# A change to a kernel

A Trainium2 kernel in raw Bass. Each change is traced through the code before it is run; then its result is given, and at the end why.

## The inputs

From the reference program:

~~~python
D_MODEL = 2048
BATCH = 1
SEQ = 512
DEPTH = 1
GRID_W = 64
HEAD_DIM = 128
MIX_WIDTH = D_MODEL
NA_WIDTH = MIX_WIDTH // 2
DA_WIDTH = MIX_WIDTH - NA_WIDTH
NA_HEADS = NA_WIDTH // HEAD_DIM
DA_HEADS = DA_WIDTH // HEAD_DIM
DA_QK_DIM = HEAD_DIM // 2
NA_WIN_ROWS_MAX = 8
NA_WIN_COLS = 16
T5_BUCKETS = 32
T5_MAX_DIST = 128
D_FF = -(-8 * D_MODEL // (3 * 256)) * 256
Q_BLOCK = 128
EPS = 1e-6
PROJ_WIDTH = 3 * NA_WIDTH + 2 * DA_HEADS * 2 * DA_QK_DIM + DA_WIDTH
kernel_name = "hybrid_na_diffattn_adaln_block"
_drawn_inputs = setup_inputs
def setup_inputs(seed: int = 0) -> dict:
    key = jax.random.key(seed)
    ks = jax.random.split(key, 20)
    f32 = jnp.float32
    D = D_MODEL
    nrm = lambda k, shape, s: jax.random.normal(k, shape, f32) * s
    return {
        "x": nrm(ks[0], (BATCH, SEQ, D), 1.0),
        "c": nrm(ks[1], (BATCH, D), 1.0),
        "w_ada": nrm(ks[2], (DEPTH, D, 6 * D), 0.5 * D ** -0.5),
        "b_ada": nrm(ks[3], (DEPTH, 6 * D), 0.01),
        "norm1_g": 1.0 + nrm(ks[4], (DEPTH, D), 0.02),
        "w_in": nrm(ks[5], (DEPTH, D, PROJ_WIDTH), D ** -0.5),
        "na_rpb": nrm(ks[6], (DEPTH, NA_HEADS, 2 * NA_WIN_ROWS_MAX - 1, 2 * NA_WIN_COLS - 1), 0.5),
        "na_out_g": 1.0 + nrm(ks[7], (DEPTH, NA_WIDTH), 0.02),
        "da_lambda": nrm(ks[8], (DEPTH, 4, DA_QK_DIM), 0.1),
        "da_subln_g": 1.0 + nrm(ks[9], (DEPTH, HEAD_DIM), 0.02),
        "t5_table": nrm(ks[10], (T5_BUCKETS, DA_HEADS), 0.5),
        "w_out": nrm(ks[11], (DEPTH, MIX_WIDTH, D), MIX_WIDTH ** -0.5),
        "norm2_g": 1.0 + nrm(ks[12], (DEPTH, D), 0.02),
        "w_gate": nrm(ks[13], (DEPTH, D, D_FF), D ** -0.5),
        "w_up": nrm(ks[14], (DEPTH, D, D_FF), D ** -0.5),
        "w_down": nrm(ks[15], (DEPTH, D_FF, D), D_FF ** -0.5),
        "final_g": 1.0 + nrm(ks[16], (D,), 0.02),
    }
def setup_inputs(seed=0):
    import zlib
    import numpy as np
    out = dict(_drawn_inputs(seed))
    spreads = {}
    factors = {'b_ada': 3.978,
     'norm1_g': 8.0,
     'na_out_g': 8.0,
     'da_lambda': 5.745,
     'da_subln_g': 8.0,
     't5_table': 2.825,
     'norm2_g': 8.0,
     'final_g': 2.906}
    for name, (base, spread) in spreads.items():
        noise = np.random.default_rng([zlib.crc32(name.encode()), seed]).standard_normal(out[name].shape)
        drawn = base * np.exp(spread * noise) if base else spread * noise
        out[name] = __import__('jax').numpy.asarray(drawn.astype(out[name].dtype))
    for name, factor in factors.items():
        out[name] = (out[name] * factor).astype(out[name].dtype)
    return out
~~~

## The kernel

This version passes the check below. Parts that the changes do not touch are left out, as marked.

~~~python
import math
from contextlib import ExitStack
import numpy as np
import concourse.bass as bass
from concourse import mybir
from concourse.alu_op_type import AluOpType as ALU
F32 = mybir.dt.float32
F32R = mybir.dt.float32r
ACT = mybir.ActivationFunctionType
AX = mybir.AxisListType
P = 128
D = 2048
S = 512
KT = D // P
QB = S // P
NH = 16
NAH = 8
GW = 64
WIN = 16
RR, RC = 15, 31
FF = 5632
FT = FF // P
CH = 4
FC = FT // CH
HALF = KT // 2
PW = HALF * P
DK = (6, 5)
EPS = 1e-6
LAM_INIT = 0.8 - 0.6 * math.exp(-0.3 * 0)
BIG = 1e30
LAG = 1
BW = 2 * (NAH - 1) * GW
RAW_A, RAW_B = 6, 4
FIRST = 2
KA, KB = 8, 5
NK = KA + KB
HEAD0 = KT + 2 * KB
WO0 = 6 * NH
assert HEAD0 + 4 * NK == 6 * NK
AO = 8
ADA = {"na4": (6, -6), "da4": (2, 48 - 2 * (NAH + 1)), "da6": (8, 56 - 8 * NK)}
ADA_O = 72
MIX_POOL = 12
MLP0 = WO0 + 2 * KT
CP = 4 * FC + 2 * KT
PAD = 64
def bucket_starts():
    n = np.arange(S)
    large = 8 + np.floor(2 * np.log2(np.maximum(n, 1) / 8) + 1e-9).astype(int)
    b = np.where(n < 8, n, np.minimum(large, 15))
    return [int(np.argmax(b == t)) for t in range(16)] + [S]
def layer(nc, x, c, w_ada, b_ada, norm1_g, w_first, w_in, rpb, na_g, lam_p, sub_g, t5, w_out, norm2_g, w_gu, w_down,
          final_g, out):
    ctx = ExitStack()
    with ctx:
        def sb(name, cols, dt=F32, parts=P):
            return ctx.enter_context(nc.sbuf_tensor(name, [parts, cols], dt))
        def sem(name):
            return ctx.enter_context(nc.semaphore(name))
        def bank(name):
            return ctx.enter_context(nc.psum_tensor(name, [P, S], F32))
        H_hi = sb("H_hi", KT * S, F32R)
        H_lo = sb("H_lo", KT * S, F32R)
        x_at = (nc.sbuf_base + 31) // 32 * 32
        X = sb("X", KT * S)
# ... lines 66 to 71 left out
        sq = sb("sq", 2 * S)
        sqacc = sb("sqacc", S)
        root = sb("root", S)
        rstd = sb("rstd", S)
        ones = sb("ones", P)
# ... lines 77 to 81 left out
        gn1, gn2, gfin = sb("gn1", KT), sb("gn2", KT), sb("gfin", KT)
# ... lines 83 to 89 left out
        LINE = 128
# ... lines 91 to 104 left out
        PT = [[split_att[:, S * (2 * i + w):S * (2 * i + w + 1)] for w in range(2)] for i in range(2)]
# ... lines 106 to 115 left out
        rpb_d = nc.dram_tensor("rpb_d", [2 * PAD + NAH * RR * RC], F32, kind="Internal")
        t5_d = nc.dram_tensor("t5_d", [NAH, 1024], F32, kind="Internal")
        keys_d = nc.dram_tensor("keys_d", [NK, P, S], F32, kind="Internal")
# ... lines 119 to 121 left out
        Ob = bank("O")
        Mb = bank("M")
# ... lines 124 to 148 left out
        last_sq, last_added, diag_made, rstd_spread = sem("last_sq"), sem("last_added"), sem("diag_made"), sem("rstd_spread")
        q_high, k_high, v_high, t_high = sem("q_high"), sem("k_high"), sem("v_high"), sem("t_high")
        q_out, k_out, v_out = sem("q_out"), sem("k_out"), sem("v_out")
        scored, biased, exped = sem("scored"), sem("biased"), sem("exped")
        inv_made, lam_part, probs = sem("inv_made"), sem("lam_part"), sem("probs")
        turned, turned_out = sem("turned"), sem("turned_out")
        v_turned, v_ready = sem("v_turned"), sem("v_ready")
        weighed, o_out = sem("weighed"), sem("o_out")
        o_sq, o_sum, o_log, o_rstd = sem("o_sq"), sem("o_sum"), sem("o_log"), sem("o_rstd")
        bias_in, bias_ok, bias_step = sem("bias_in"), sem("bias_ok"), sem("bias_step")
        acc_zero = sem("acc_zero")
        pool_sq, sq_added = sem("pool_sq"), sem("sq_added")
        na_scaled = sem("na_scaled")
        mix_hi, mix_ready, mix_ready_p = sem("mix_hi"), sem("mix_ready"), sem("mix_ready_p")
        x_new = sem("x_new")
        t_made, h2_hi = sem("t_made"), sem("h2_hi")
        mlp_ready = sem("mlp_ready")
        gated, f_made, f_hi = sem("gated"), sem("f_made"), sem("f_hi")
        dve_passed, pool_passed = sem("dve_passed"), sem("pool_passed")
        y_made, y_out = sem("y_made"), sem("y_out")
        def blocks(ap):
            return ap.rearrange("p (q t) -> p q t", t=P)
        def w_parts(slot):
            if slot < 2:
                return W_hi[:, slot * PW:slot * PW + PW], W_lo[:, slot * PW:slot * PW + PW]
            return W2_hi[:, :], W2_lo[:, :]
        def landings(slot, group):
            return 16 * group + 16 * (3, 3, 4, 4, 1 - NK, 1 - NK)[slot]
        SUM_PE = (5, 7, 9, 11, 13, 15)
        SUM_DVE = tuple(k for k in range(KT) if k not in SUM_PE)
        KEY_SLOTS = (0, 1, 4, 5)
        LATE_SLOTS = (2, 3, 0, 1)
        def piece_no(p, w, each):
            return 4 * p + (HEAD0 + w) if each == 4 else 6 * p + w
        def pieces_of(p):
            return 4 if p < NK else 6
        PAIR1 = [(b, k) for k in range(HALF) for b in range(2)]
        PAIR2 = [(0, k) for k in range(HALF, HALF + LAG)]
        for k in range(HALF + LAG, KT - 1):
            PAIR2 += [(0, k), (1, k - LAG)]
        PAIR2 += [(1, k) for k in range(KT - 1 - LAG, KT - 1)] + [(0, KT - 1), (1, KT - 1)]
        PAIR_SRC = (0, 2, 1, 3)
        def wait_before(eng, passed, what, value):
            eng.wait_ge(what, value)
            if not isinstance(value, int):
                eng.sem_inc(passed, 1)
        def backwards(ap):
            return blocks(ap)[:, :, ::-1]
        def ada_of(p, form):
            each, u0 = ADA[form]
            return each * p + u0, each
        def q_scale(kind):
            return float(P) ** -0.5 if kind == "na" else float(P // 2) ** -0.5
        def score_no(a, kind):
            return 4 * a if kind == "na" else 8 * a - 4 * NAH
        block = ctx.enter_context(nc.Block())
        @block.sync
        def _(sp):
            def load(slot, src, cols):
                sp.dma_start(raw[:, slot * PW:slot * PW + cols], src).then_inc(raw_in[slot], 16)
            def load_head(p, w, each):
                piece = w + 2 * (each == 4 and w >= 2)
                if isinstance(p, int) and p < FIRST:
                    half, c0 = piece % 2, (3 * p + piece // 2) * P
                    sp.dma_start(blocks(raw[:, w * PW:w * PW + PW]),
                                 w_first[HALF * half:HALF * half + HALF, :, c0:c0 + P].rearrange("k p c -> p k c"))\
                        .then_inc(raw_in[w], 16)
                    return
                load(w, w_in[bass.ds(6 * p + (piece - 6 * FIRST), 1)].rearrange("a p n -> (a p) n"), PW)
            def load_key(p):
                sp.dma_start(key_land, keys_d.ap()[bass.ds(p, 1)].rearrange("a p n -> (a p) n")).then_inc(key_in, 16)
            def load_ada(half, u):
                sp.dma_start(adar[:, half * 1024:half * 1024 + 1024],
                             w_ada[bass.ds(64 + u, 1)].rearrange("a p n -> (a p) n")).then_inc(ada_in[half], 16)
            def load_mod(i):
                if i >= 4:
                    sp.wait_ge(mod_dot, i - 3)
                row = 2 * KT * (1 - i // KT) + 2 * (i % KT)
                sp.dma_start(mod_rows[i % 4].rearrange("p (j c) -> p j c", j=2),
                             w_ada[row:row + 2].rearrange("j p c -> p j c")).then_inc(mod_in[i % 4], 16)
            def load_keys(k):
                if k >= 4:
                    sp.wait_ge(lo_done, k - 3)
                r0 = KEY_SLOTS[k % 4] * PW
                sp.dma_start(blocks(raw[:, r0:r0 + 2 * P]),
                             w_first[k].rearrange("p (h w c) -> p h w c", h=2, w=3)[:, :, 1, :]).then_inc(keys_in[k % 4], 16)
                c0 = (k % HALF) * P
                rows = w_in[0:6 * (KA - FIRST)].rearrange("(h w) p c -> p h w c", w=6)
                sp.dma_start(blocks(raw[:, r0 + 2 * P:r0 + KA * P]), rows[:, :, 2 + k // HALF, c0:c0 + P])\
                    .then_inc(keys_in[k % 4], 16)
            def load_late(i):
                slot = LATE_SLOTS[i % 4]
                if i in (2, 3):
                    sp.wait_ge(lo_done, KT - 4 + i - 1)
                elif i >= 4:
                    sp.wait_ge(lo_done, KT + i - 3)
                load(slot, w_in[6 * (KA - FIRST + i // 2) + 2 + i % 2], PW)
# ... lines 246 to 264 left out
            def next_head(p, each, v, loads):
                if v < loads:
                    if loads > each and v >= each:
                        sp.wait_ge(k_out, p + 1)
                    else:
                        sp.wait_ge(lo_done, piece_no(p, v, each) + 1)
                    load_head(p + 1, v, loads)
            for w in range(4):
                next_head(0, 4, w, 4)
            for s in range(4):
                sp.wait_ge(key_stored[s], 16 * len(range(s, NK, 4)))
            sp.wait_ge(k_out, 1)
            load_key(1)
            def head_loads(p, form, each, loads):
                u, dots = ada_of(p, form)
                for v in range(max(dots, loads)):
                    next_head(p, each, v, loads)
                    if v == 3 and loads == 4:
                        sp.wait_ge(k_out, p + 1)
                        load_key(p + 1)
                    if v >= dots:
                        continue
                    if not isinstance(p, int) or u + v >= 2:
                        sp.wait_ge(ada_dot, u + (v - 1))
                    load_ada(v % 2, u + v)
# ... lines 290 to 303 left out
            def load_out_ada(i, v):
                sp.dma_start(first[v], w_ada[bass.ds(AO * i + (64 + ADA_O - AO + v), 1)].rearrange("a p n -> (a p) n"))\
                    .then_inc(first_in[v], 16)
# ... lines 307 to 318 left out
                sp.wait_ge(lo_done, MLP0 - 4 + j + 1)
                load(j, w_gu[PAIR_SRC[j]], PW)
            def mlp_loads(cc, f0):
                n0 = CP * cc + MLP0
                with sp.Fori(f0, FC) as f:
                    for j in range(4):
                        sp.wait_ge(lo_done, n0 + 4 * f + (j - 3))
                        load(j, w_gu[bass.ds(cc * (4 * FC) + 4 * f + j, 1)].rearrange("a p n -> (a p) n"), PW)
                with sp.Fori(0, KT // 2) as m:
                    for j in range(4):
                        sp.wait_ge(lo_done, n0 + 4 * m + (4 * FC + j - 3))
                        src = w_down[bass.ds(cc * KT + 2 * m + j // 2, 1)].rearrange("a p n -> (a p) n")
                        k0 = DK[0] * P * (j % 2)
                        load(j, src[:, k0:k0 + DK[j % 2] * P], DK[j % 2] * P)
            mlp_loads(0, 1)
            with sp.Fori(1, CH) as cc:
                mlp_loads(cc, 0)
            for g in range(KT // 2):
                sp.wait_ge(y_made, 2 * g + 2)
                sp.dma_start(out[:, 2 * g * S:2 * (g + 1) * S], X[:, 2 * g * S:2 * (g + 1) * S]).then_inc(y_out, 16)
            sp.wait_ge(y_out, 16 * KT // 2)
        @block.tensor
        def _(pe):
            def tile(bank, w, j, src_hi, src_lo, k, start, stop):
                wh, wl = w[0][:, j * P:j * P + P], w[1][:, j * P:j * P + P]
                xh, xl = src_hi[:, k * S:k * S + S], src_lo[:, k * S:k * S + S]
                pe.matmul(bank[:, :], wh, xh, start=start, stop=False)
                pe.matmul(bank[:, :], wh, xl, start=False, stop=False)
                return pe.matmul(bank[:, :], wl, xh, start=False, stop=stop)
            def piece(n, slot, bank, src_hi, src_lo, kts, last_k, between=()):
                pe.wait_ge(lo_done, n + 1)
                for j, k in enumerate(kts):
                    if j in between:
                        between[j]()
                    mm = tile(bank, w_parts(slot), j, src_hi, src_lo, k, k == 0, k == last_k)
                mm.then_inc(used, 1)
            def pair(n, banks, ready, between1=(), between2=()):
                for order, slots, n1, between in ((PAIR1, (0, 2), n, between1), (PAIR2, (1, 2), n + 2, between2)):
                    seen = set()
                    for i, (b, k) in enumerate(order):
# ... lines 359 to 366 left out
                        if k % HALF == HALF - 1:
                            mm.then_inc(used, 1)
            def half_kts(h):
                return range(HALF * h, HALF * h + HALF)
            def scores(a, kind, q):
# ... lines 372 to 377 left out
                for m in range(maps):
# ... lines 379 to 384 left out
                    pe.matmul(Sb[t % 2][:, :], qh[r, cols], kl[r, :], start=False, stop=False)
                    pe.matmul(Sb[t % 2][:, :], ql[r, cols], kh[r, :], start=False, stop=True).then_inc(scored, 1)
            def turn_v(a, kind):
                pe.wait_ge(v_out, a + 1)
                if kind == "da" and not (isinstance(a, int) and a == NAH):
                    pe.wait_ge(o_log, a - NAH)
                for k in range(QB):
                    tr = pe.transpose(Mb[:, k * P:k * P + P], vT[:, k * P:k * P + P], ident[:, :])
                tr.then_inc(v_turned, 1)
            def turn_probs(a, k):
                if k == 0:
                    pe.wait_ge(probs, 4 * a + 4)
                if k >= 2 or not isinstance(a, int) or a > 0:
                    pe.wait_ge(turned_out, 4 * a + (k - 1))
                for q in range(QB):
                    tr = pe.transpose(Tb[k % 2][:, q * P:q * P + P], E0[q][:, k * P:k * P + P], ident[:, :])
                tr.then_inc(turned, 1)
            def weigh(a, k):
                if k == 0:
                    pe.wait_ge(v_ready, a + 1)
                    if not isinstance(a, int) or a > 0:
                        pe.wait_ge(o_out, a)
                pe.wait_ge(turned_out, 4 * a + (k + 1))
                hi, lo = PT[k % 2]
                cols = slice(k * P, k * P + P)
                pe.matmul(Ob[:, :], V_hi[:, cols], hi, start=(k == 0), stop=False)
                pe.matmul(Ob[:, :], V_hi[:, cols], lo, start=False, stop=False)
                pe.matmul(Ob[:, :], V_lo[:, cols], hi, start=False, stop=(k == QB - 1)).then_inc(weighed, 1)
            def head_sum(a):
                pe.wait_ge(o_sq, a - (NAH - 1))
                pe.matmul(Mb[:, :], ones[:, :], sq[:, 0:S], start=True, stop=True).then_inc(o_sum, 1)
            def all_sum(n_added):
                pe.wait_ge(sq_added, n_added)
                pe.matmul(Mb[:, :], ones[:, :], sqacc[:, :], start=True, stop=True).then_inc(stat_made, 1)
            def head_piece(p, w, each, between=()):
                piece(piece_no(p, w, each), w % 2, Pb[(w // 2) % 2], H_hi, H_lo, half_kts(w % 2), KT - 1, between)
            def col_sum(n):
                pe.wait_ge(last_added, n)
                for q in range(QB):
                    mm = pe.matmul(Mb[:, q:q + 1], sqacc[:, q * P:q * P + P], ones[:, 0:1], start=True, stop=True)
                mm.then_inc(stat_made, 1)
                for q in range(QB):
                    pe.wait_ge(diag_made, 4 * n + (q - 3))
                    mm = pe.matmul(Mb[:, q * P:q * P + P], ones[:, :], sq[:, S + q * P:S + q * P + P], start=True, stop=True)
                mm.then_inc(rstd_spread, 1)
            def at_mid(f, *args):
                return {HALF // 2: lambda: f(*args)}
            def na_step4(p, a):
                scores(a, "na", 0)
                head_piece(p, 0, 4, {2: lambda: scores(a, "na", 1), 5: lambda: scores(a, "na", 2)})
                head_piece(p, 1, 4, {0: lambda: scores(a, "na", 3), 3: lambda: turn_v(a, "na")})
                pe.wait_ge(v_out, p)
                head_piece(p, 2, 4, {0: lambda: turn_probs(a, 0), 2: lambda: turn_probs(a, 1),
                                     4: lambda: (weigh(a, 0), turn_probs(a, 2)),
                                     7: lambda: (weigh(a, 1), turn_probs(a, 3))})
                pe.wait_ge(q_out, p + 1)
                head_piece(p, 3, 4, {2: lambda: weigh(a, 2), 5: lambda: weigh(a, 3)})
            def da_step4(p, a, prev):
                scores(a, "da", 0)
                head_piece(p, 0, 4, {2: lambda: head_sum(a - 1) if prev else None, 4: lambda: scores(a, "da", 1)})
                head_piece(p, 1, 4, {1: lambda: scores(a, "da", 2), 6: lambda: turn_v(a, "da")})
                pe.wait_ge(v_out, p)
                head_piece(p, 2, 4, {0: lambda: scores(a, "da", 3)})
                pe.wait_ge(q_out, p + 1)
                head_piece(p, 3, 4, {0: lambda: turn_probs(a, 0), 1: lambda: turn_probs(a, 1),
                                     3: lambda: (weigh(a, 0), turn_probs(a, 2)),
                                     5: lambda: (weigh(a, 1), turn_probs(a, 3)), 7: lambda: weigh(a, 2)})
                weigh(a, 3)
# ... lines 453 to 484 left out
            for k in SUM_PE:
                pe.wait_ge(sq_made, k + 1)
                pe.matmul(Mb[:, :], ones[:, :], sq1[k % 4], start=(k == SUM_PE[0]), stop=False).then_inc(sq_summed, 1)
            pe.wait_ge(sq_folded, len(SUM_DVE) - 1)
            pe.matmul(Mb[:, :], ones[:, :], rstd[:, :], start=False, stop=True).then_inc(sq_summed, 1)
            pe.wait_ge(id_ready, 2)
            pe.wait_ge(cs_ready, D // S)
            pe.wait_ge(log_made, 1)
            for k in range(KT):
                pe.wait_ge(lo_done, k + 1)
                pe.wait_ge(h_ready, k + 1)
                for b in range(KA):
                    mm = tile(key_banks[b], w_parts(k % 2), b, H_hi, H_lo, k, k == 0, k == KT - 1)
                mm.then_inc(used, 1)
            for j in range(KB):
                pe.wait_ge(key_out, j + 1 if j < 2 else KA + j - 1)
# ... lines 501 to 503 left out
            for h in range(2):
                head_piece(0, h, 4, {j: lambda k=k: pe.wait_ge(h_shifted, k + 1) for j, k in enumerate(half_kts(h))})
            pe.wait_ge(key_out, NK)
            head_piece(0, 2, 4)
# ... lines 508 to 519 left out
            def mix_tile(k):
                pe.wait_ge(mix_ready_p, k + 1) if k < MIX_POOL else pe.wait_ge(mix_ready, k - MIX_POOL + 1)
# ... lines 522 to 537 left out
            def gate_up(n0, f):
                for g in range(2):
                    yield g
                    for h in range(2):
                        piece(n0 + 4 * f + (2 * g + h), h, Pb[g], H_hi, H_lo, half_kts(h), KT - 1)
            def chunk(cc, peel):
                n0 = CP * cc + MLP0
                f0 = 0
                if peel:
                    pair(n0, Pb, lambda k: pe.wait_ge(mlp_ready, k + 1))
                    f0 = 1
                with pe.Fori(f0, FC) as f:
                    for g in gate_up(n0, f):
                        pe.wait_ge(f_made if g else gated, cc * FC + f)
                with pe.Fori(0, KT // 2) as i:
                    for b in range(2):
                        m = 2 * i + b
                        pe.wait_ge(x_new, cc * KT + m + (KT - 1))
                        for h in range(2):
                            pe.wait_ge(mlp_ready, cc * FC + (KT + (DK[0] if h == 0 else FC)))
                            piece(n0 + 2 * m + (4 * FC + h), h, Tb[b], F_hi, F_lo,
                                  range(DK[0] * h, DK[0] * h + DK[h]), FC - 1)
            chunk(0, True)
            with pe.Fori(1, CH) as cc:
                chunk(cc, False)
            col_sum(2)
        @block.scalar
        def _(act):
            def split(n, slot, raw_slot, count, cols=PW, slot_free=2):
                act.wait_ge(raw_in[raw_slot], count)
                if slot_free:
                    act.wait_ge(used, n + (1 - slot_free))
                act.activation(w_parts(slot)[0][:, 0:cols], raw[:, raw_slot * PW:raw_slot * PW + cols],
                               ACT.Copy).then_inc(hi_done, 1)
            def split_head(p, w, each):
                split(piece_no(p, w, each), w % 2, w, landings(w, p))
            def exp(a, kind, q):
                maps = 1 if kind == "na" else 2
                for m in range(maps):
                    t = q * maps + m
                    act.wait_ge(biased, score_no(a, kind) + (t + 1))
                    e = E0[q] if m == 0 else E1[q % 2]
                    act.activation(e, e, ACT.Exp, bias=nmax[:, t:t + 1], scale=-1.0, accum_out=rs[:, t:t + 1])\
                        .then_inc(exped, 1)
            def take_out(p, w, each, bank, dst, what, scale):
                act.wait_ge(used, piece_no(p, w, each) + 1)
                act.activation(dst, blocks(bank[:, :]) if w == 1 else bank[:, :], ACT.Copy, scale=scale).then_inc(what, 1)
            def take_turned(a, k):
                act.wait_ge(turned, 4 * a + (k + 1))
                if k >= 2 or not isinstance(a, int) or a > 0:
                    act.wait_ge(weighed, 4 * a + (k - 1))
                act.activation(PT[k % 2][0], Tb[k % 2][:, :], ACT.Copy).then_inc(t_high, 1)
            def take_v_high(a):
                act.wait_ge(v_turned, a + 1)
                act.activation(V_hi, Mb[:, :], ACT.Copy).then_inc(v_high, 1)
            def o_square(a):
                act.wait_ge(weighed, 4 * a + 4)
                act.activation(sq[:, 0:S], Ob[:, :], ACT.Square).then_inc(o_sq, 1)
            def inverse_root(width, log_sem, n, done):
                act.activation(root[:, :], Mb[:, :], ACT.Ln, bias=eps[:, 0:1], scale=1.0 / width).then_inc(log_sem, 1)
                act.wait_ge(log_sem, n)
                act.activation(rstd[:, :], root[:, :], ACT.Exp, scale=-0.5).then_inc(done, 1)
            def o_rooted(a):
                act.wait_ge(o_sum, a - (NAH - 1))
                inverse_root(P, o_log, a - (NAH - 1), o_rstd)
            def all_root(n, width):
                act.wait_ge(stat_made, n - 1) if n > 1 else act.wait_ge(sq_summed, len(SUM_PE) + 1)
                inverse_root(width, log_made, n, root_made)
            def col_root(n):
                act.activation(root_warm[:, :], eps[:, :], ACT.Sqrt)
                act.wait_ge(x_new, KT if n == 3 else KT * (CH + 1))
                act.activation(sq[:, 0:S], X[:, (KT - 1) * S:], ACT.Square).then_inc(last_sq, 1)
                if n == 3:
                    split_out(KT // 2, 2, 1, 3)
                act.wait_ge(stat_made, n - 1)
                act.activation(rs[:, 0:QB], Mb[:, 0:QB], ACT.Sqrt, bias=eps[:, 0:1], scale=1.0 / D).then_inc(root_made, 1)
            def take_key(p):
                act.wait_ge(key_in, 16 * p + 16)
                act.activation(k_hi, key_land, ACT.Copy).then_inc(k_high, 1)
            def na_step4(p, pkind, a):
                split_head(p, 1, 4)
# ... lines 619 to 689 left out
            def mix_high(k):
                act.activation(H_hi[:, k * S:k * S + S], X[:, k * S:k * S + S], ACT.Copy).then_inc(mix_hi, 1)
            for dst, src in ((bT, b_ada), (gn1, norm1_g), (gsub, sub_g), (gn2, norm2_g), (gfin, final_g), (gna, na_g)):
                act.dma_start(dst[:, :], src).then_inc(par_in, 16)
            act.dma_start(lams[:, :], lam_p.partition_broadcast(P)).then_inc(par_in, 16)
            def square(k):
                act.wait_ge(x_in[k // 2], 16)
                if k - 4 in SUM_PE:
                    act.wait_ge(sq_summed, SUM_PE.index(k - 4) + 1)
                elif k >= 4:
                    act.wait_ge(sq_folded, max(1, SUM_DVE.index(k - 4)))
                act.activation(sq1[k % 4], X[:, k * S:k * S + S], ACT.Square).then_inc(sq_made, 1)
            for k in range(KT):
# ... lines 703 to 709 left out
            for k in range(KT):
# ... lines 711 to 713 left out
                r0 = KEY_SLOTS[k % 4] * PW
                act.activation(w_parts(k % 2)[0], raw[:, r0:r0 + PW], ACT.Copy).then_inc(hi_done, 1)
                act.wait_ge(xn_made, k + 1)
                act.activation(H_hi[:, k * S:k * S + S], X[:, k * S:k * S + S], ACT.Copy).then_inc(h_hi, 1)
            def split_late(i):
                split(KT + i, i % 2, LATE_SLOTS[i % 4], 16 * (i // 4 + 1))
            def take_early_key(e):
                act.wait_ge(used, KT if e < KA else KT + 2 * (e - KA) + 2)
                if e >= 4:
                    act.wait_ge(key_stored[e % 4], 16 * (e // 4))
                bank = key_banks[e] if e < KA else Pb[(e - KA + 1) % 2]
                act.activation(key_stage[e % 4], bank[:, :], ACT.Copy).then_inc(key_out, 1)
            def shift_high(k):
                act.activation(H_hi[:, k * S:k * S + S], X[:, k * S:k * S + S], ACT.Identity, bias=mod[:, k:k + 1])\
                    .then_inc(shift_hi, 1)
# ... lines 729 to 774 left out
            def split_out(i, j, slot=None, slot_free=2):
                if j == 4:
                    i, j = i + 1, 0
                split(4 * i + (WO0 + j), j % 2 if slot is None else slot, j, landings(j, i + NH),
                      slot_free=slot_free)
# ... lines 780 to 813 left out
            def mlp_group(cc, q):
                return (CP // 4) * cc + q + (NH + KT // 2)
            def split_gu(cc, f, j, slot_free=2):
                split(CP * cc + MLP0 + 4 * f + j, j % 2, j, landings(j, mlp_group(cc, f)), slot_free=slot_free)
            def split_down(cc, i, j):
                split(CP * cc + MLP0 + 4 * i + (4 * FC + j), j % 2, j, landings(j, mlp_group(cc, i + FC)), DK[j % 2] * P)
            def gate_up(cc, f, nxt):
# ... lines 821 to 832 left out
                act.wait_ge(f_made, cc * FC + f + 1)
                act.activation(F_hi[:, bass.ds(f * S, S)], ftile, ACT.Copy).then_inc(f_hi, 1)
            def down(cc, i, nxt):
                for j in range(1, 4):
                    split_down(cc, i, j)
                if nxt:
                    nxt()
            def chunk(cc, last_one, f0=0):
                if f0:
                    gate_up(cc, 0, lambda: split_gu(cc, 1, 0, 4))
                with act.Fori(f0, FC - 1) as f:
                    gate_up(cc, f, lambda: split_gu(cc, f + 1, 0))
                gate_up(cc, FC - 1, lambda: split_down(cc, 0, 0))
                with act.Fori(0, KT // 2 - 1) as i:
                    down(cc, i, lambda: split_down(cc, i + 1, 0))
                down(cc, KT // 2 - 1, None if last_one else lambda: split_gu(cc + 1, 0, 0))
            chunk(0, False, 1)
            with act.Fori(1, CH - 1) as cc:
                chunk(cc, False)
            chunk(CH - 1, True)
            col_root(4)
        @block.vector
        def _(dve):
            def split(n, slot, raw_slot, cols=PW):
                dve.wait_ge(hi_done, n + 1)
                hi, lo = w_parts(slot)
                dve.tensor_tensor(lo[:, 0:cols], raw[:, raw_slot * PW:raw_slot * PW + cols], hi[:, 0:cols].bitcast(F32),
                                  ALU.subtract).then_inc(lo_done, 1)
            def split_head(p, w, each):
                split(piece_no(p, w, each), w % 2, w)
            def dot(wt, acc, count_sem):
                half = acc % 2
                dve.tensor_tensor_reduce(wt, wt, csb[:, half * 1024:half * 1024 + 1024], 1.0, 0.0, ALU.mult, ALU.add,
                                         st[:, acc:acc + 1]).then_inc(count_sem, 1)
            def ada(p, form, v):
                u, _ = ada_of(p, form)
                if v == 0:
                    dve.wait_ge(kept, p)
                dve.wait_ge(ada_in[v % 2], 8 * u + 16 * (v // 2 + 1))
                dot(adar[:, (v % 2) * 1024:(v % 2) * 1024 + 1024], v, ada_dot)
# ... lines 873 to 890 left out
            def normalise(a, kind, q):
                t0 = score_no(a, kind)
                if kind == "na":
                    if q == 0:
                        dve.wait_ge(exped, t0 + 4)
                        dve.reciprocal(rr[:, 0:4], rs[:, 0:4]).then_inc(inv_made, 1)
                        dve.wait_ge(inv_made, a + 1)
                    dve.tensor_scalar(E0[q], E0[q], rr[:, q:q + 1], None, ALU.mult).then_inc(probs, 1)
                    return
                dve.wait_ge(exped, t0 + (2 * q + 2))
# ... lines 901 to 912 left out
            def take_v(a):
                dve.wait_ge(v_high, a + 1)
                dve.tensor_tensor(V_lo, Mb[:, :], V_hi.bitcast(F32), ALU.subtract).then_inc(v_ready, 1)
            def turned_low(a, k):
                dve.wait_ge(t_high, 4 * a + (k + 1))
                hi, lo = PT[k % 2]
                dve.tensor_tensor(lo, Tb[k % 2][:, :], hi.bitcast(F32), ALU.subtract).then_inc(turned_out, 1)
            def q_low(a, bank, kind):
                dve.wait_ge(q_high, a + 1)
                dve.scalar_tensor_tensor(blocks(q_lo[:, :]), backwards(bank[:, :]), -q_scale(kind), blocks(q_hi.bitcast(F32)),
                                         ALU.mult, ALU.subtract).then_inc(q_out, 1)
            def k_low(a, src):
                dve.wait_ge(k_high, a + 1)
                dve.tensor_tensor(k_lo[:, :], src, k_hi.bitcast(F32), ALU.subtract).then_inc(k_out, 1)
            def take_o(a, kind):
                dst = blocks(X[:, bass.ds(a * S, S)])
                if kind == "na":
                    dve.wait_ge(weighed, 4 * a + 4)
                    dve.tensor_copy(dst, backwards(Ob[:, :])).then_inc(o_out, 1)
                    return
                dve.wait_ge(o_rstd, a - (NAH - 1))
                dve.scalar_tensor_tensor(dst, backwards(Ob[:, :]), gsub[:, 0:1], backwards(rstd[:, :]), ALU.mult, ALU.mult)\
                    .then_inc(o_out, 1)
            def col_rstd(n):
                dve.wait_ge(sq_added, NAH + (n - 2) * (KT - 1))
                dve.wait_ge(last_sq, n - 2)
                dve.tensor_tensor(sqacc[:, :], sqacc[:, :], sq[:, 0:S], ALU.add).then_inc(last_added, 1)
                if n == 3:
                    split(MLP0 + 2, 1, 2)
                dve.wait_ge(root_made, n)
                dve.reciprocal(rr[:, 0:QB], rs[:, 0:QB]).then_inc(rstd_made, 1)
                dve.wait_ge(rstd_made, n - 2)
                for q in range(QB):
                    dve.tensor_scalar(sq[:, S + q * P:S + q * P + P], ident[:, :], rr[:, q:q + 1], None, ALU.mult)\
                        .then_inc(diag_made, 1)
                dve.wait_ge(rstd_spread, n - 2)
            def all_rstd(n):
                dve.wait_ge(root_made, n)
            def keep(p, form):
                u, each = ada_of(p, form)
                dve.wait_ge(ada_dot, u + each)
                dve.tensor_copy(modp[:, bass.ds(u + 64, each)], st[:, 0:each]).then_inc(kept, 1)
# ... lines 955 to 1070 left out
            def na_scale(ks):
                for k in ks:
                    xk = X[:, k * S:k * S + S]
                    dve.scalar_tensor_tensor(xk, xk, gna[:, k:k + 1], rstd[:, :], ALU.mult, ALU.mult)\
                        .then_inc(na_scaled, 1)
            def add_mod(lo, hi, done):
                halves = modp[:, 2 * lo:2 * hi].rearrange("p (n h) -> p n h", h=2)
                dve.tensor_tensor(mod[:, lo:hi], halves[:, :, 0], halves[:, :, 1], ALU.add).then_inc(mod_ready, 1)
                dve.wait_ge(mod_ready, done + 1)
                dve.tensor_tensor(mod[:, lo:hi], mod[:, lo:hi], bT[:, lo:hi], ALU.add).then_inc(mod_ready, 1)
                dve.wait_ge(mod_ready, done + 2)
# ... lines 1082 to 1094 left out
            def mod_row(i):
                dve.wait_ge(mod_in[i % 4], 16 * (i // 4 + 1))
                col = KT + i if i < KT else i - KT
                dve.tensor_tensor_reduce(mod_rows[i % 4], mod_rows[i % 4], csb[:, :], 1.0, 0.0, ALU.mult, ALU.add,
                                         modp[:, col:col + 1]).then_inc(mod_dot, 1)
            def scale_column(k):
                dve.wait_ge(mod_dot, k + 1)
                dve.tensor_scalar(s1[:, k:k + 1], modp[:, KT + k:KT + k + 1], mod[:, KT + k:KT + k + 1], gn1[:, k:k + 1],
                                  ALU.add, ALU.mult).then_inc(s1_made, 1)
            def scale_x(k):
                xk = X[:, k * S:k * S + S]
                dve.wait_ge(s1_made, k + 1)
                dve.scalar_tensor_tensor(xk, xk, s1[:, k:k + 1], rstd[:, :], ALU.mult, ALU.mult).then_inc(xn_made, 1)
            def h_low(k):
                dve.wait_ge(h_hi, k + 1)
                dve.tensor_tensor(H_lo[:, k * S:k * S + S], X[:, k * S:k * S + S],
                                  H_hi[:, k * S:k * S + S].bitcast(F32), ALU.subtract).then_inc(h_ready, 1)
            def split_keys(k):
                dve.wait_ge(hi_done, k + 1)
                hi, lo = w_parts(k % 2)
                r0 = KEY_SLOTS[k % 4] * PW
                dve.tensor_tensor(lo, raw[:, r0:r0 + PW], hi.bitcast(F32), ALU.subtract).then_inc(lo_done, 1)
# ... lines 1117 to 1127 left out
            def split_late(i):
                split(KT + i, i % 2, LATE_SLOTS[i % 4])
            def shift_low(k):
                dve.wait_ge(shift_hi, k + 1)
                dve.scalar_tensor_tensor(H_lo[:, k * S:k * S + S], X[:, k * S:k * S + S], mod[:, k:k + 1],
                                         H_hi[:, k * S:k * S + S].bitcast(F32), ALU.add, ALU.subtract)\
                    .then_inc(h_shifted, 1)
# ... lines 1135 to 1142 left out
            for m in range(2):
                dve.tensor_tensor_reduce(lams[:, 128 * m:128 * m + 64], lams[:, 128 * m:128 * m + 64], lams[:, 128 * m + 64:128 * m + 128],
                                         1.0, 0.0, ALU.mult, ALU.add, ldot[:, m:m + 1]).then_inc(lam_dot, 1)
            dve.tensor_scalar(gsub[:, :], gsub[:, :], 1.0 - LAM_INIT, None, ALU.mult).then_inc(kept, 1)
            split_head(0, 0, 4)
            for k in range(HALF):
# ... lines 1149 to 1175 left out
            def mix_low(k):
                dve.wait_ge(mix_hi, k + 1)
                dve.tensor_tensor(H_lo[:, k * S:k * S + S], X[:, k * S:k * S + S],
                                  H_hi[:, k * S:k * S + S].bitcast(F32), ALU.subtract).then_inc(mix_ready, 1)
# ... lines 1180 to 1200 left out
            def update_x(m, bank, g0, n_used):
                dve.wait_ge(used, n_used)
                xm = X[:, bass.ds(m * S, S)]
                dve.scalar_tensor_tensor(xm, bank[:, :], mod[:, bass.ds(m + g0, 1)], xm, ALU.mult, ALU.add)\
                    .then_inc(x_new, 1)
# ... lines 1206 to 1209 left out
                def ada_out(v):
                    dve.wait_ge(first_in[v], 16 * i)
                    dot(first[v], v, first_dot)
# ... lines 1213 to 1257 left out
            def scaled(k):
                if k >= 4:
                    dve.wait_ge(mlp_ready, k - 3)
                dve.scalar_tensor_tensor(E0[k % 4], X[:, k * S:k * S + S], s2[:, k:k + 1], Mb[:, :],
                                         ALU.mult, ALU.mult).then_inc(t_made, 1)
            def h2_low(k):
                dve.wait_ge(h2_hi, k + 1)
                dve.scalar_tensor_tensor(H_lo[:, k * S:k * S + S], E0[k % 4], mod[:, 3 * KT + k:3 * KT + k + 1],
                                         H_hi[:, k * S:k * S + S].bitcast(F32), ALU.add, ALU.subtract)\
                    .then_inc(mlp_ready, 1)
# ... lines 1268 to 1275 left out
            def gate_up(cc, f, last_one):
# ... lines 1277 to 1284 left out
                dve.wait_ge(mlp_ready, t + KT)
                dve.tensor_tensor(ftile, gate, Pb[1][:, :], ALU.mult).then_inc(f_made, 1)
                dve.wait_ge(f_hi, t + 1)
                dve.tensor_tensor(F_lo[:, bass.ds(f * S, S)], ftile, F_hi[:, bass.ds(f * S, S)].bitcast(F32),
                                  ALU.subtract).then_inc(mlp_ready, 1)
            def down(cc, i, nxt):
                n = CP * cc + MLP0 + 4 * FC + 4 * i
                split(n + 1, 1, 1, DK[1] * P)
                split(n + 2, 0, 2, DK[0] * P)
                update_x(2 * i, Tb[0], 5 * KT, n + 2)
                split(n + 3, 1, 3, DK[1] * P)
                if nxt:
                    split(n + 4, 0, 0, nxt)
                update_x(2 * i + 1, Tb[1], 5 * KT, n + 4)
            def chunk(cc, last_one, f0=0):
                if f0:
                    gate_up(cc, 0, False)
                with dve.Fori(f0, FC - 1) as f:
                    gate_up(cc, f, False)
                gate_up(cc, FC - 1, True)
                with dve.Fori(0, KT // 2 - 1) as i:
                    down(cc, i, DK[0] * P)
                down(cc, KT // 2 - 1, 0 if last_one else PW)
            chunk(0, False, 1)
            with dve.Fori(1, CH - 1) as cc:
                chunk(cc, False)
            chunk(CH - 1, True)
            col_rstd(4)
            for k in range(KT):
                xk = X[:, k * S:k * S + S]
                dve.scalar_tensor_tensor(xk, xk, gfin[:, k:k + 1], Mb[:, :], ALU.mult, ALU.mult).then_inc(y_made, 1)
        @block.gpsimd
        def _(pool):
            small = raw[0:NAH, 2 * PW:3 * PW]
            rpb_rows = raw[0:NAH, 3 * PW:3 * PW + RR * RC]
            t5_cols = raw[0:NAH, 3 * PW + S:3 * PW + S + 32]
            zeros = raw[0:1, 3 * PW + S + 32:3 * PW + S + 32 + PAD]
            pool.dma_start(rpb_rows, rpb).then_inc(tab_in, 16)
            pool.dma_start(t5_cols, t5).then_inc(tab_in, 16)
            pool.memset(small[0:NAH, :], 0.0).then_inc(tab_ready, 1)
            pool.memset(zeros, 0.0).then_inc(tab_ready, 1)
            pool.memset(ident[:, :], 0.0).then_inc(id_ready, 1)
            pool.memset(sqacc[:, :], 0.0).then_inc(acc_zero, 1)
            pool.wait_ge(tab_in, 32)
            pool.tensor_scalar(rpb_rows, rpb_rows, -1.0, None, ALU.mult).then_inc(tab_ready, 1)
            pool.tensor_scalar(t5_cols, t5_cols, -1.0, None, ALU.mult).then_inc(tab_ready, 1)
            pool.wait_ge(tab_ready, 4)
            starts = bucket_starts()
            for t in range(16):
# ... lines 1334 to 1350 left out
            def grid_of():
                return bias.rearrange("p (i c) -> p i c", c=GW)
            def na_bias_load(a):
                grid = grid_of()
                for r in range(2):
                    src = bass.AP(rpb_d, PAD + r * RC + WIN - GW,
                                  [[RR * RC, NAH], [1, GW], [RC, 2 * (NAH - 1)], [1, GW]])
                    pool.dma_start(grid[GW * r:GW * r + GW], src[bass.ds(a, 1)].rearrange("a p i c -> (a p) i c"))\
                        .then_inc(bias_in, 16)
# ... lines 1360 to 1374 left out
            def na_bias(a):
                na_bias_load(a)
                na_bias_mask(a)
            def da_bias(a):
                src = bass.AP(t5_d, 0, [[1024, NAH], [1, P], [1, BW]])
                pool.dma_start(bias, src[bass.ds(a - NAH, 1)].rearrange("a p u -> (a p) u")).then_inc(bias_in, 16)
            def add_square(k, n):
                xk = X[:, bass.ds(k * S, S)]
                pool.tensor_tensor(sq[:, S:2 * S], xk, xk, ALU.mult).then_inc(pool_sq, 1)
                pool.wait_ge(pool_sq, n + 1)
                pool.tensor_tensor(sqacc[:, :], sqacc[:, :], sq[:, S:2 * S], ALU.add).then_inc(sq_added, 1)
                pool.wait_ge(sq_added, n + 1)
            pool.wait_ge(id_ready, 2)
            pool.wait_ge(acc_zero, 1)
# ... lines 1389 to 1407 left out
            for k in range(MIX_POOL):
                pool.wait_ge(mix_hi, k + 1)
                pool.tensor_tensor(H_lo[:, k * S:k * S + S], X[:, k * S:k * S + S], H_hi[:, k * S:k * S + S].bitcast(F32),
                                   ALU.subtract).then_inc(mix_ready_p, 1)
            for g in range(4):
                pool.wait_ge(mix_ready_p, 4 * g + 4) if g < MIX_POOL // 4 else \
                    pool.wait_ge(mix_ready, 4 * g + 4 - MIX_POOL)
                pool.dma_start(X[:, 4 * g * S:4 * (g + 1) * S], x[:, 4 * g * S:4 * (g + 1) * S]).then_inc(xb_in[g], 16)
            pool.wait_ge(acc_zero, 2)
            with pool.Fori(0, KT - 1) as m:
                pool.wait_ge(x_new, m + 1)
                add_square(m, m + NAH)
            pool.wait_ge(stat_made, 2)
            pool.memset(sqacc[:, :], 0.0).then_inc(acc_zero, 1)
            pool.wait_ge(acc_zero, 3)
            with pool.Fori(0, KT - 1) as m:
                pool.wait_ge(x_new, m + (CH * KT + 1))
                add_square(m, m + (NAH + KT - 1))
def kernel(x, c, w_ada, b_ada, norm1_g, w_in, na_rpb, na_out_g, da_lambda, da_subln_g, t5_table, w_out, norm2_g,
           w_gate, w_up, w_down, final_g):
    import concourse.bacc as bacc
    from concourse.bass_utils import run_bass_kernel_spmd
    def columns(v):
        return np.asarray(v).reshape(-1, P).T
    def pieces(w, blocks):
        return np.asarray(w).reshape(2, HALF, P, blocks, P).transpose(3, 0, 2, 1, 4).reshape(2 * blocks, P, PW)
    wi = np.asarray(w_in[0]).reshape(D, 2, 3, NAH, P).transpose(0, 1, 3, 2, 4).reshape(D, 3 * D)
    n_first = 3 * FIRST * P
    gu = np.stack([pieces(w_gate[0], FT).reshape(FT, 2, P, PW), pieces(w_up[0], FT).reshape(FT, 2, P, PW)], axis=1)
    arrays = {
        "x": np.asarray(x)[0].T.reshape(KT, P, S).transpose(1, 0, 2).reshape(P, KT * S),
        "c": np.asarray(c),
        "w_ada": np.asarray(w_ada[0]).T.reshape(6 * KT, P, 2, 1024).transpose(0, 2, 1, 3).reshape(12 * KT, P, 1024),
        "b_ada": columns(b_ada[0]), "norm1_g": columns(norm1_g[0]),
        "w_first": wi[:, :n_first].reshape(KT, P, n_first),
        "w_in": pieces(wi[:, n_first:], 3 * (NH - FIRST)),
        "rpb": np.asarray(na_rpb[0]).reshape(NAH, RR * RC),
        "na_g": columns(na_out_g[0]),
        "lam_p": np.asarray(da_lambda[0]).reshape(4 * 64),
        "sub_g": columns(da_subln_g[0]),
        "t5": np.asarray(t5_table).T,
        "w_out": pieces(w_out[0], KT),
        "norm2_g": columns(norm2_g[0]),
        "w_gu": gu.reshape(4 * FT, P, PW),
        "w_down": np.asarray(w_down[0]).reshape(CH, FC, P, KT, P).transpose(0, 3, 2, 1, 4).reshape(CH * KT, P, FC * P),
        "final_g": columns(final_g),
    }
    nc = bacc.Bacc("TRN2", target_bir_lowering=False, num_devices=1)
    ins, args = {}, []
    for name, a in arrays.items():
        a = np.ascontiguousarray(a)
        ins["in_" + name] = a
        args.append(nc.dram_tensor("in_" + name, a.shape, mybir.dt.from_np(a.dtype), kind="ExternalInput").ap())
    args.append(nc.dram_tensor("out_0", (P, KT * S), F32, kind="ExternalOutput").ap())
    layer(nc, *args)
    r = run_bass_kernel_spmd(nc, [ins], core_ids=[0])
    y = r.results[0]["out_0"]
    return np.ascontiguousarray(y.reshape(P, KT, S).transpose(1, 0, 2).reshape(D, S).T).reshape(1, S, D)
~~~

## The check

Each version is built for the chip and then run in the instruction-level simulator with its race detector on. The run must end, and the outputs must be finite and agree with the reference within bounds. A version can fail by a data race, a semaphore race, a deadlock, NaN or inf, wrong values, a read of memory that it has not written, or a refusal by the build. The simulator fills memory that was never written with NaN and refuses most reads of bytes that still belong to an earlier tile. The race detector takes semaphore waits and drains, with what follows from them, as order. Queue order serves between TensorE's matmuls and transposes, except in the row-tile case below; on another engine it does not order a compute instruction's write after an earlier compute instruction's read, whatever the distance. It also counts as data races, when nothing orders them, two engines on one PSUM bank and 32-partition quadrant, reads included; two matmuls from different row tiles of one tiling mode into one bank and quadrant; and two Pool instructions in which different Q7 cores both read or both write the same 16 partitions, the cores being counted from each operand's start partition. A wait on an engine's compute instruction covers its earlier compute instructions. Most reads of SBUF or PSUM bytes last written under another tensor's name are refused, padding included.

## Change 1, to the kernel above

~~~diff
--- before.py
+++ after.py
@@ -41,6 +41,7 @@
 ADA = {"na4": (6, -6), "da4": (2, 48 - 2 * (NAH + 1)), "da6": (8, 56 - 8 * NK)}
 ADA_O = 72
 MIX_POOL = 12
+Y_POOL = (5, 9, 13)
 MLP0 = WO0 + 2 * KT
 CP = 4 * FC + 2 * KT
 PAD = 64
@@ -166,6 +167,8 @@
         gated, f_made, f_hi = sem("gated"), sem("f_made"), sem("f_hi")
         dve_passed, pool_passed = sem("dve_passed"), sem("pool_passed")
         y_made, y_out = sem("y_made"), sem("y_out")
+        y_scaled, spread_twice = sem("y_scaled"), sem("spread_twice")
+        spread_kept, y_made_p = sem("spread_kept"), sem("y_made_p")
         def blocks(ap):
             return ap.rearrange("p (q t) -> p q t", t=P)
         def w_parts(slot):
@@ -334,7 +337,9 @@
             with sp.Fori(1, CH) as cc:
                 mlp_loads(cc, 0)
             for g in range(KT // 2):
-                sp.wait_ge(y_made, 2 * g + 2)
+                sp.wait_ge(y_made, len([k for k in range(2 * g + 2) if k not in Y_POOL]))
+                if 2 * g + 1 in Y_POOL:
+                    sp.wait_ge(y_made_p, Y_POOL.index(2 * g + 1) + 1)
                 sp.dma_start(out[:, 2 * g * S:2 * (g + 1) * S], X[:, 2 * g * S:2 * (g + 1) * S]).then_inc(y_out, 16)
             sp.wait_ge(y_out, 16 * KT // 2)
         @block.tensor
@@ -561,6 +566,9 @@
             with pe.Fori(1, CH) as cc:
                 chunk(cc, False)
             col_sum(2)
+            for q in range(QB):
+                mm = pe.matmul(Ob[:, q * P:q * P + P], ones[:, :], sq[:, S + q * P:S + q * P + P], start=True, stop=True)
+            mm.then_inc(spread_twice, 1)
         @block.scalar
         def _(act):
             def split(n, slot, raw_slot, count, cols=PW, slot_free=2):
@@ -851,6 +859,12 @@
                 chunk(cc, False)
             chunk(CH - 1, True)
             col_root(4)
+            for k in Y_POOL:
+                act.wait_ge(sq_added, NAH + (KT - 1) + k + 1)
+                act.activation(X[:, k * S:k * S + S], X[:, k * S:k * S + S], ACT.Copy, scale=gfin[:, k:k + 1])\
+                    .then_inc(y_scaled, 1)
+            act.wait_ge(spread_twice, 1)
+            act.activation(rstd[:, :], Ob[:, :], ACT.Copy).then_inc(spread_kept, 1)
         @block.vector
         def _(dve):
             def split(n, slot, raw_slot, cols=PW):
@@ -1311,8 +1325,9 @@
             chunk(CH - 1, True)
             col_rstd(4)
             for k in range(KT):
-                xk = X[:, k * S:k * S + S]
-                dve.scalar_tensor_tensor(xk, xk, gfin[:, k:k + 1], Mb[:, :], ALU.mult, ALU.mult).then_inc(y_made, 1)
+                if k not in Y_POOL:
+                    xk = X[:, k * S:k * S + S]
+                    dve.scalar_tensor_tensor(xk, xk, gfin[:, k:k + 1], Mb[:, :], ALU.mult, ALU.mult).then_inc(y_made, 1)
         @block.gpsimd
         def _(pool):
             small = raw[0:NAH, 2 * PW:3 * PW]
@@ -1423,6 +1438,10 @@
             with pool.Fori(0, KT - 1) as m:
                 pool.wait_ge(x_new, m + (CH * KT + 1))
                 add_square(m, m + (NAH + KT - 1))
+            pool.wait_ge(spread_kept, 1)
+            for i, k in enumerate(Y_POOL):
+                pool.wait_ge(y_scaled, i + 1)
+                pool.tensor_tensor(X[:, k * S:k * S + S], X[:, k * S:k * S + S], rstd[:, :], ALU.mult).then_inc(y_made_p, 1)
 def kernel(x, c, w_ada, b_ada, norm1_g, w_in, na_rpb, na_out_g, da_lambda, da_subln_g, t5_table, w_out, norm2_g,
            w_gate, w_up, w_down, final_g):
     import concourse.bacc as bacc
~~~

### Trace

1. The hunks in order.
   - `Y_POOL = (5, 9, 13)` is a new constant.
   - Four semaphores are new: `y_scaled`, `spread_twice`, `spread_kept`, `y_made_p`.
   - Sync, output loop: the `y_made` count drops the three tiles, and a `y_made_p` wait is added for groups with 2g+1 in `Y_POOL`.
   - Tensor: after `col_sum(2)`, four matmuls read `ones` and `sq[:, S:2S]` and write bank `Ob`, then increment `spread_twice`.
   - Scalar: after `col_root(4)`, X tiles 5, 9 and 13 are scaled in place by `gfin`, then `Ob` is copied to `rstd`.
   - Vector: the final loop skips the three tiles.
   - Pool: after its last Fori, the three X tiles are multiplied by `rstd`.

2. Semaphore values behind the scalar wait `sq_added >= NAH + (KT - 1) + k + 1`. For k=5 this is 8+15+6 = 29. In the last Pool loop, `add_square(m, m + (NAH + KT - 1))` has n = m+23, and its second instruction brings `sq_added` to n+1 = m+24. For m=0 that is 24, for m=5 it is 29, for m=13 it is 37 and for m=14 it is 38. Does the base of 23 agree with the passing code? `col_rstd(3)` waits 8+15 = 23 and `col_rstd(4)` waits 8+30 = 38. The values 29, 33 and 37 each name the add of the same tile.

3. Can the scalar write of X[5] race with Pool's squaring of X[5]? Pool does `tensor_tensor(sq[:, S:2 * S], xk, xk)` with `pool_sq`, then `pool.wait_ge(pool_sq, n + 1)` before the add that increments `sq_added`. At 29 the square has completed. The value of X[5] must also be final: Pool waited `x_new >= m + 65`, which is 70 for m=5. `x_new` counts 16 from the output projection and 16 per chunk, so 16+48+6 = 70 is chunk 3's update of tile 5. Besides that, `col_root(4)` has waited `x_new >= 80`. Nothing remains open on X[5], X[9] or X[13] before the scale.

4. Is `gfin` landed for the scalar engine? It is loaded with `.then_inc(par_in, 16)`. The waits on `par_in` lie in omitted lines. The printed vector tail reads `gfin` with no `par_in` wait after the last `update_x`, so in the passing code a vector instruction before that tail, or something it waited on, likely orders the load. `act.wait_ge(x_new, KT * (CH + 1))` equals 80, the last update by the vector engine, and covers that engine's earlier work and waits. `col_rstd(4)` is printed too and contains only `sq_added`, `last_sq`, `root_made`, `rstd_made` and `rstd_spread` waits, so a possible later source of the order would come through those. Of their producers, Pool's last loop prints only `x_new` and its own semaphores, and the tensor tail only `used`-chain waits. The order therefore dates from before the last update, and the scalar engine inherits it.

5. Is the scale operand legal? `activation(..., ACT.Copy, scale=gfin[:, k:k + 1])` gives a [128,1] F32 SBUF pointer. The Trainium skill, in "ScalarE: Activation LUTs", says that scale and bias may each be an immediate or a [128,1] per-partition pointer, applied before the function. Its tables page notes that id 128 or 129 gets Copy operand handling, with no restriction on scale. Bias stays at its default. Input and output are the same access pattern, elementwise, so no overlap shift arises. `Copy` sits in every table set, so no missing entry follows the `Sqrt`.

6. The extra matmuls. They follow `col_sum(2)`, whose last wait is `diag_made >= 4*2 + 0 = 8`, with four increments from each of `col_rstd(3)` and `col_rstd(4)`. All four diagonal blocks in `sq[:, S:2S]` are therefore written. Could anyone rewrite `sq[:, S:2S]` during these reads? Pool's last write there precedes `sq_added` 38, which the vector engine waited for; the later Pool instructions touch X and `rstd` only. The vector tail writes X only. The scalar tail writes X and `rstd`. The region stays stable.

7. Is bank `Ob` free? Its readers are `take_o` on vector and `o_square` on scalar, and any omitted uses. `col_sum(2)` begins with `pe.wait_ge(last_added, 2)`. That add comes after every earlier vector instruction, and after `dve.wait_ge(last_sq, 2)`, which covers scalar work through the square in `col_root(4)`. The scalar instruction after it is a `Sqrt` from `Mb`. So all older `Ob` reads are ordered before the new writes. Each matmul has `start=True, stop=True` on its own 128 columns; a start clears bits of the whole bank but no data, and none of the four accumulates, so the earlier columns keep their values. The result equals the `Mb` spread.

8. PSUM bank conflicts in the tail: the vector engine reads `Mb` while TensorE writes `Ob`, and later while the scalar engine reads `Ob`. `Ob` and `Mb` are separate 2 KiB banks. The scalar read waits `spread_twice >= 1`, attached to the fourth matmul, and matmuls complete in program order. Pool never touches PSUM.

9. The write `act.activation(rstd[:, :], Ob[:, :], ...)`. Could an old reader of `rstd` be live? Printed readers are the early TensorE `sq_summed` matmul, `scale_x`, `take_o` and `na_scale`. All precede the last `update_x` or `last_added`; the scalar engine waited for `x_new` 80 and `stat_made` 3, which cover both queues. `col_root` uses `rs`, not `rstd`. `rstd` is its own `sb` tensor and is written under that name just before Pool reads it, so no stale or foreign bytes are read.

10. Pool tail. `spread_kept >= 1` comes after all three scales in the scalar queue; `y_scaled` reaches 3. For i=0 the wait is 1 (tile 5), for i=1 it is 2 (tile 9), for i=2 it is 3 (tile 13). Both inputs and the output are F32 SBUF on all 128 partitions, so each core keeps its own 16 partitions. The three multiplies write disjoint tiles and share only a read of `rstd` by the same cores. The neighbour before them, the last add of `add_square`, is awaited by `sq_added`.

11. Output counts.
    - g=0: wait `y_made` 2.
    - g=1: 4.
    - g=2: tiles 0-5 minus tile 5 give 5, plus `y_made_p` 1.
    - g=3: 7.
    - g=4: 8, with `y_made_p` 2.
    - g=5: 10.
    - g=6: 11, with `y_made_p` 3.
    - g=7: 13.

    The vector loop makes exactly 13 increments in tile order: tile 4 is the fifth, tile 8 the eighth, tile 12 the eleventh, tile 15 the thirteenth. Tile 7 in g=3 is increment 7. Every DMA starts after both of its tiles. `y_out` still reaches 128. Each new semaphore has a single incrementing engine.

12. Could the tail form a cycle? The vector engine needs `sq_added` 38, which Pool produces before it waits for `spread_kept`; it also needs `last_sq`, which the scalar engine issues before its new waits. Then `last_added`, column sums, `root_made`, diagonals, the spread and `spread_twice` follow in sequence. The scalar waits 29, 33 and 37 depend only on Pool's loop, which depends only on `x_new`. Every chain ends.

13. Values: tiles 5, 9 and 13 become (X·gfin)·rstd, against X·gfin·`Mb` in one instruction. The difference is at most rounding. The row sums of squares used unscaled X, since each scale follows its own square.

14. Resources: no SBUF or PSUM is added, and the four semaphores add to a list partly omitted, under the 256 on the core, of which some are reserved. The printed names are below that.

15. No fault was found. The riskiest new access is the in-place scalar scale of X[5] beside Pool's squaring; `act.wait_ge(sq_added, NAH + (KT - 1) + k + 1)` closes it. The remaining doubt is the builder's treatment of a pointer scale with `Copy` and the omitted `par_in` wait. The forecast is a pass.

Verdict before the run: it passes the check (chance of passing: 90 in 100).

### Result

The version passed the check. It also gave the right result on a Trainium2 chip.

## Why change 1 passed

A near version failed with a data race:

~~~text
PsumBankConflict: PSUM bank conflict (core 0): Activation READ(M) and the earlier DVE READ(M) both use PSUM bank 7, partitions 0-31, and nothing orders them: the earlier instruction is DVE instruction #1586 and engine Activation is only synchronized with DVE instructions through #1574.
[cut]
~~~

From that version to this one:

~~~diff
--- before.py
+++ after.py
@@ -42,5 +42,5 @@
 ADA_O = 72
 MIX_POOL = 12
-Y_POOL = (3, 7, 11, 13)
+Y_POOL = (5, 9, 13)
 MLP0 = WO0 + 2 * KT
 CP = 4 * FC + 2 * KT
@@ -168,5 +168,6 @@
         dve_passed, pool_passed = sem("dve_passed"), sem("pool_passed")
         y_made, y_out = sem("y_made"), sem("y_out")
-        y_scaled, spread_kept, y_made_p = sem("y_scaled"), sem("spread_kept"), sem("y_made_p")
+        y_scaled, spread_twice = sem("y_scaled"), sem("spread_twice")
+        spread_kept, y_made_p = sem("spread_kept"), sem("y_made_p")
         def blocks(ap):
             return ap.rearrange("p (q t) -> p q t", t=P)
@@ -566,4 +567,7 @@
                 chunk(cc, False)
             col_sum(2)
+            for q in range(QB):
+                mm = pe.matmul(Ob[:, q * P:q * P + P], ones[:, :], sq[:, S + q * P:S + q * P + P], start=True, stop=True)
+            mm.then_inc(spread_twice, 1)
         @block.scalar
         def _(act):
@@ -860,6 +864,6 @@
                 act.activation(X[:, k * S:k * S + S], X[:, k * S:k * S + S], ACT.Copy, scale=gfin[:, k:k + 1])\
                     .then_inc(y_scaled, 1)
-            act.wait_ge(rstd_spread, 2)
-            act.activation(rstd[:, :], Mb[:, :], ACT.Copy).then_inc(spread_kept, 1)
+            act.wait_ge(spread_twice, 1)
+            act.activation(rstd[:, :], Ob[:, :], ACT.Copy).then_inc(spread_kept, 1)
         @block.vector
         def _(dve):
~~~

The easiest break is the copy into `rstd`. In the tail the vector engine reads `Mb` in every remaining `dve.scalar_tensor_tensor(xk, xk, gfin[:, k:k + 1], Mb[:, :], ...)`, and nothing orders those reads against the scalar engine. The check's rule counts two engines on one PSUM bank and quadrant as a race, reads included; the Trainium skill, in "PSUM — Partial Sum Buffer", reports ScalarE read with VectorE read as a measured collision too.

This version repeats the four spread matmuls into `Ob`, and the scalar engine runs `act.wait_ge(spread_twice, 1)` and then reads `Ob`. Nobody else touches `Ob` by then: `pe.wait_ge(last_added, 2)` follows the older vector and scalar reads of it.

The near version waited `rstd_spread` for 2 and copied from `Mb`. Its message names exactly that: Activation READ(M) against DVE READ(M) on bank 7. The wait orders the scalar engine after the spread matmuls and, of the vector engine's work, only through the diagonal writes, so it is synchronized through #1574, while #1586 is likely one of the final multiplies.

In place, the scale of tiles 5, 9 and 13 is held behind Pool's squares by `sq_added` at 29, 33 and 37.

The trace in hindsight. The forecast was right. Step 8 decided it: "`Ob` and `Mb` are separate 2 KiB banks", with step 7 closing the older uses of `Ob`. Step 4 is false where it says "the tensor tail only `used`-chain waits": `col_sum(2)` waits `last_added` for 2 and `diag_made` for 5 to 8, and TensorE increments `used`. Its finding about `gfin` survives, but it rested on left-out `par_in` waits. Step 14 rested on a partly omitted semaphore list. The result settles that a pointer scale with `Copy` builds and gives right values, that the `gfin` load is ordered, and that the semaphores suffice.

To carry over. When a change gives a second engine a copy of a PSUM result that another engine is still reading, check reads against reads per bank: a wait on the producer does not separate the two readers, while a second copy in a bank whose older uses are finished does.
